# A change to a kernel

A Trainium2 kernel in Tile. Each change is traced through the code before it is run; then its result is given, and at the end why.

## The inputs

From the reference program:

~~~python
D_MODEL = 1024
BATCH = 1
SEQ = 512
DEPTH = 1
D_MIX = D_MODEL
W_CONF = D_MIX // 4
W_POOL = D_MIX // 4
W_SCONV = D_MIX // 4
W_ATTN = D_MIX - W_CONF - W_POOL - W_SCONV
CONF_WIDTH = 31
POOL_WINDOWS = (2, 4, 8, 16)
POOL_GROUP = W_POOL // len(POOL_WINDOWS)
SCONV_WIDTH = 3
ATTN_HEAD_DIM = 64
ATTN_HEADS = W_ATTN // ATTN_HEAD_DIM
ATTN_BLOCK = 128
SPLIT_SIZES = (W_CONF, W_CONF, W_POOL, W_SCONV, W_SCONV, W_SCONV, W_ATTN, W_ATTN, W_ATTN)
D_IN = sum(SPLIT_SIZES)
PEER_HEADS = 8
PEER_NKEYS = 128
PEER_EXPERTS = PEER_NKEYS * PEER_NKEYS
PEER_DKEY = 256
PEER_TOPK = 16
PEER_CHUNK = 128
DEEPNORM_ALPHA = (2 * DEPTH) ** 0.25
DEEPNORM_BETA = (8 * DEPTH) ** -0.25
LN_EPS = 1e-5
kernel_name = "hybrid_headgroup_peer_deepnorm"
_first_inputs = setup_inputs
_narrow_inputs = setup_inputs
~~~

The reference program's inputs, by name, type and shape:

~~~text
x: float32 [1, 512, 1024]
w_in: float32 [1, 1024, 2304]
conv_a_w: float32 [1, 31, 256]
conv_a_b: float32 [1, 256]
norm_a_g: float32 [1, 256]
norm_a_b: float32 [1, 256]
pool_w: float32 [1, 4, 64, 64]
pool_scale: float32 [1, 256]
conv_c_w: float32 [1, 3, 256]
w_out: float32 [1, 1024, 1024]
ln1_g: float32 [1, 1024]
ln1_b: float32 [1, 1024]
peer_wq: float32 [1, 1024, 2048]
peer_keys: float32 [1, 8, 2, 128, 128]
peer_u: float32 [1, 16384, 1024]
peer_v: float32 [1, 16384, 1024]
ln2_g: float32 [1, 1024]
ln2_b: float32 [1, 1024]
~~~

## The kernel

This version passes the check below. Parts that the changes do not touch are left out, as marked.

~~~python
from collections import deque
from contextlib import ExitStack
import numpy as np
import concourse.bass as bass
import concourse.tile as tile
from concourse import mybir
from concourse._compat import with_exitstack
F32 = mybir.dt.float32
FR = mybir.dt.float32r
F16 = mybir.dt.float16
BF = mybir.dt.bfloat16
I32 = mybir.dt.int32
U32 = mybir.dt.uint32
AF = mybir.ActivationFunctionType
OP = mybir.AluOpType
AX = mybir.AxisListType
PSUM = bass.MemoryType.PSUM
ALPHA = 2.0 ** 0.25
EPS = 1e-5
NEG = -1e30
T = 512
D = 1024
NI = 128
NB = T // 128
NH = 8
TOPK = 16
WINDOWS = (2, 4, 8, 16)
ROWLEN = [TOPK // (a + 1) for a in range(TOPK)]
START = np.concatenate([[0], np.cumsum(ROWLEN)[:-1]]).astype(np.float32)
NCAND = int(sum(ROWLEN))
ROWGROUPS = []
for _a in range(TOPK):
    if ROWGROUPS and ROWGROUPS[-1][2] == ROWLEN[_a]:
# ... lines 34 to 57 stand in the diff
    ntri = -(p[:, None] >= p[None, :]).astype(np.float32)
    mneg = (p[:, None] >= p[None, :]).astype(np.float32) * np.float32(NEG)
    nones = -np.ones((128, 128), np.float32)
    mean = np.full((128, 128), 1.0 / 256, np.float32)
    icnt = np.zeros((128, 2, 16), np.float32)
    for c in range(2):
        for h in range(2):
# ... lines 65 to 71 left out
    parts = dict(ident=ident, ntri=ntri, mneg=mneg, nones=nones, mean=mean, icnt=icnt.reshape(128, 32),
                 dstart=dstart, start=start, rank=rank, iota=iota)
    where, o = {}, 0
    for k, a in parts.items():
        where[k] = (o, a.shape[1])
        o += a.shape[1]
    return np.ascontiguousarray(np.concatenate(list(parts.values()), axis=1)), where
CST, WHERE = constants()
# ... lines 80 to 88 stand in the diff
    wts = ctx.enter_context(tc.tile_pool(name="wts", bufs=1))
    xtp = ctx.enter_context(tc.tile_pool(name="xtp", bufs=1))
    psw = ctx.enter_context(tc.tile_pool(name="psw", bufs=2, space=PSUM))
    dram = ctx.enter_context(tc.tile_pool(name="dram", bufs=1, space=bass.MemoryType.DRAM))
    def copy_act(o, i, scale=1.0):
        return act.activation(o, i, AF.Copy, scale=scale)
    def sub(o, a, b, eng=dve):
        eng.tensor_tensor(out=o, in0=a, in1=b, op=OP.subtract)
    def split(raw, hi, lo, eng=dve):
        copy_act(hi, raw)
        sub(lo, raw, hi.bitcast(F32), eng)
    def load_raw(src):
        raw = wts.tile([128, 8, 128], F32, name="wraw", bufs=3)
        sp.dma_start(raw, src)
        return raw
    def split_w(raw, eng=dve, where=wts, bufs=2):
        hi = where.tile([128, 8, 128], FR, name="whi", bufs=bufs)
        lo = where.tile([128, 8, 128], FR, name="wlo", bufs=bufs)
        split(raw, hi, lo, eng)
        return hi, lo
    def three_pass(ps, lhs, rhs, start, stop):
        (lh, ll), (rh, rl) = lhs, rhs
        pe.matmul(ps, lh, rh, start=start, stop=False)
        pe.matmul(ps, lh, rl, start=False, stop=False)
        pe.matmul(ps, ll, rh, start=False, stop=stop)
    def mm8(ps, w, xs, cols, ks=range(8)):
        for k in ks:
            three_pass(ps, (w[0][:, k, :], w[1][:, k, :]), (xs[0][:, k, cols], xs[1][:, k, cols]), k == 0, k == 7)
    ident = const.tile([128, 128], F32, name="ident")
    iota = const.tile([128, 128, 4], F16, name="iota")
    eps = const.tile([128, 1], F32, name="eps")
    one = const.tile([128, 1], F32, name="one")
    startc = const.tile([128, TOPK, TOPK], F16, name="startc")
    rankc = const.tile([128, TOPK, TOPK], F16, name="rankc")
    dstart = const.tile([128, TOPK], F32, name="dstart")
    i1T = const.tile([128, ND], F16, name="i1T")
# ... lines 125 to 137 stand in the diff
        fps = mixps.enter_context(tc.tile_pool(name="mps", bufs=1, space=PSUM))
        xh = mx.tile([128, 8, T], FR, name="bigh")
        xl = mx.tile([128, 8, T], FR, name="bigl")
        order = [2, 0, 12, 14, 16, 17, 3, 1, 13, 15, 4, 5, 10, 6, 11, 7, 8, 9]
        raws, splits = {}, {}
        def fetch(i):
            if i < len(order):
                raws[i] = load_raw(w_in[order[i]])
        def ready(i, eng=pool):
            if i in raws:
                splits[i] = split_w(raws.pop(i), eng)
        def ready_halves(i, eng):
            raw = raws.pop(i)
            splits[i] = [wts.tile([128, 8, 128], FR, name=n, bufs=2) for n in ("whi", "wlo")]
            for k in (slice(0, 4), slice(4, 8)):
                split(raw[:, k], *(t[:, k] for t in splits[i]), eng)
        xr = mx.tile([128, 8, T], F32, name="wo")
        def load_x(k):
            sp.dma_start(xr[:, k, :], xT[:, k, :])
        def split_x(k):
            split(xr[:, k, :], xh[:, k, :], xl[:, k, :])
        zero = mx.tile([128, T], BF, name="sp", bufs=1)
        dve.memset(zero, 0.0)
        wps = psw.tile([128, T], F32, name="w")
# ... lines 162 to 175 left out
        sp.dma_start(cva, conv_a)
        va = mx.tile([128, 4, 2], F32, name="va")
        sp.dma_start(va, vec_a)
        cs = mx.tile([128, NCS], F32, name="cs")
        sp.dma_start(cs, cst[:, :NCS])
        cs2 = mx.tile([128, CST.shape[1] - NCS], F32, name="ab", bufs=1)
        sp.dma_start(cs2, cst[:, NCS:])
        cvc = mx.tile([128, 2, 3], F32, name="cvc")
        sp.dma_start(cvc, conv_c)
        pw = mx.tile([128, 2, 128], F32, name="pw")
        pool.memset(pw, 0.0)
        for g in range(4):
            h = 64 * (g % 2)
            sp.dma_start(pw[h:h + 64, g // 2, h:h + 64], pool_w[g])
# ... lines 190 to 194 left out
        dve.tensor_copy(ident, cut("ident"))
        identb = mx.tile([128, 128], BF, name="identb")
        dve.tensor_copy(identb, cut("ident"))
        mneg = mx.tile([128, 128], BF, name="mneg")
# ... lines 199 to 203 left out
        ntri, nones, meanm = cut("ntri"), cut("nones"), cut("mean")
        tri = [mx.tile([128, 128], FR, name=n) for n in ("trir", "onesr")]
# ... lines 206 to 208 left out
        fills = deque()
        def soon(n, h):
            fills.insert(n, lambda: attn_p(h))
        def fill(n):
            for _ in range(n):
                if fills:
                    fills.popleft()()
        step = [0]
        begun = {}
        def begin(i):
            last = i == len(order) - 1
            ps = psw.tile([128, T], F32, name="w") if last else fps.tile([128, T], F32, name="b", bufs=3)
            mm8(ps, splits.pop(i), (xh, xl), slice(0, T))
            begun[i] = ps
        def project(n, consume):
# ... lines 224 to 227 left out
            ps = begun.pop(i)
# ... lines 229 to 238 left out
        def put(n, dst, c, scale=1.0):
            project(n, lambda ps: copy_act(dst[:, c, :], ps, scale=scale))
        def put_v(n, c):
            vT = mx.tile([128, T], F32, name="sg", bufs=2)
            project(n, lambda ps: copy_act(vT, ps))
# ... lines 244 to 249 left out
        OFF = [0, 512, 1024, 896]
        NK = [512, 384, 256, 128]
# ... lines 252 to 267 left out
        def attn_p(h):
            z, ab = att[h]
            s = mx.tile([128, 1280], F32, name="sp", bufs=1)
            dve.scalar_tensor_tensor(s, z[:, :1280], 0.0, ab, op0=OP.max, op1=OP.add)
            hi = mx.tile([128, 1280 - 128], FR, name="sh", bufs=1)
            lo = mx.tile([128, 1280 - 128], FR, name="ab", bufs=1)
# ... lines 274 to 279 left out
        def attn_s(h):
            z, s, hi, lo = att[h]
            for b in range(NB):
                for j in range(b, NB):
                    zb, cc = z[:, OFF[b] + 128 * (j - b):OFF[b] + NK[b]], slice(OFF[j], OFF[j] + NK[j])
                    last = j == NB - 1
# ... lines 286 to 348 left out
        def pool_in(n, c):
# ... lines 350 to 362 left out
            every = slice(0, 128)
# ... lines 364 to 391 left out
        for hf in range(2):
# ... lines 393 to 418 left out
        pm = fps.tile([128, T], F32, name="b", bufs=3)
# ... lines 420 to 422 left out
        for c in range(2):
            sub(hA[:, c, :], hA[:, c, :], pm)
            act.activation(sq[c], hA[:, c, :], AF.Square)
        ysp, wsp = {}, {}
        def y_split(k, y, hi, lo, eng=dve):
            copy_act(hi, y)
            sub(lo, y, hi.bitcast(F32), eng)
            ysp[k] = (hi, lo)
        def wo_split(k, eng=dve):
            raw = wo[0][:, k:k + 2, :]
            tiles = [wts.tile([128, 8, 128], FR, name=n, bufs=2).rearrange("p a c -> p (a c)").rearrange(
                "p (k c) -> p k c", k=2) for n in ("whi", "wlo")]
            split(raw, *tiles, eng)
            for i in range(2):
                wsp[k + i] = [t[:, i, :] for t in tiles]
        short_out(0, 0)
        attn_o(3)
        ylo = mx.tile([128, 2, T], FR, name="sh", bufs=1)
        for c in range(2):
            y_split(6 + c, qT[:, c, :], mx.tile([128, T], FR, name="pp", bufs=2), ylo[:, c, :], pool)
# ... lines 443 to 445 left out
        pv = fps.tile([128, T], F32, name="b", bufs=3)
# ... lines 447 to 449 left out
        act.activation(rs, pv, AF.Sqrt, bias=eps)
        dve.reciprocal(rs, rs)
        short_out(0, 1)
        yh = mx.tile([128, 8, T], FR, name="bigh")
        ylo = mx.tile([128, 2, T], FR, name="ua")
# ... lines 455 to 457 left out
        for c in range(2):
            dve.tensor_tensor(out=hA[:, c, :], in0=hA[:, c, :], in1=rs, op=OP.mult)
            act.activation(hA[:, c, :], hA[:, c, :], AF.Silu, bias=va[:, 2, c:c + 1], scale=va[:, 1, c:c + 1])
        mixps.close()
        fps = qctx.enter_context(tc.tile_pool(name="fps", bufs=1, space=PSUM))
        xb = mx.tile([128, 4, D], F32, name="bigl")
        lnr = [mx.tile([128, D], F32, name=n, bufs=1) for n in ("ab", "sp")]
        for b in range(NB):
            sp.dma_start(xb[:, b, :], x[128 * b:128 * b + 128, :])
        for i in range(2):
            sp.dma_start(lnr[i], ln[i:i + 1, :].to_broadcast([128, D]))
        hps = [0, 1]
        hraw = {h: load_raw(wq[h]) for h in (0, 1, 2)}
        hw = {}
        korder = (6, 7, 2, 3, 4, 5, 0, 1)
        first = [fps.tile([128, 512], F32, name="b", bufs=6) for _ in range(NB)]
        def mix_first(k):
            for b in range(NB):
                s = slice(128 * b, 128 * b + 128)
                three_pass(first[b], [y[:, s] for y in ysp[k]], wsp[k], k == korder[0], k == korder[-1])
        st = [mx.tile([128, 2, 6], F32, name="st", bufs=4) for _ in range(NB)]
        def add_half(b, hf, ps):
            cc = slice(512 * hf, 512 * hf + 512)
            r = xb[:, b, cc]
            dve.scalar_tensor_tensor(r, r, ALPHA, ps, op0=OP.mult, op1=OP.add)
            dve.bn_stats(st[b][:, hf, :], r)
# ... lines 484 to 490 left out
        for c in range(2):
            y_split(c, hA[:, c, :], yh[:, 4 + c, :], mx.tile([128, T], FR, name="sg", bufs=2))
# ... lines 493 to 495 left out
        wh = mx.tile([128, 8, 512], FR, name="kvh")
        wl = mx.tile([128, 8, 512], FR, name="wo")
        for k in (6, 2, 4, 0):
            split(wo[1][:, k:k + 2, :], wh[:, k:k + 2, :], wl[:, k:k + 2, :], dve if k in (6, 2) else pool)
        for h in hps:
            hw[h] = split_w(hraw[h], pool)
# ... lines 502 to 504 left out
        def mix_second(b):
            s = slice(128 * b, 128 * b + 128)
            ps = fps.tile([128, 512], F32, name="b", bufs=6)
            for i, k in enumerate(korder):
                three_pass(ps, [y[:, s] for y in ysp[k]], (wh[:, k, :], wl[:, k, :]), i == 0, i == 7)
            add_half(b, 1, ps)
            mvs[b] = mx.tile([128, 2], F32, name="mv", bufs=2)
            dve.bn_aggr(mvs[b], st[b].rearrange("p a b -> p (a b)"))
        def mix_norm(b):
            r, mv = xb[:, b, :], mvs.pop(b)
            sd = mx.tile([128, 1], F32, name="sd", bufs=2)
# ... lines 516 to 522 stand in the diff
            x1 = x1t.pop(b)
            for q in range(2):
                ps = fps.tile([128, 4, 128], F32, name="b", bufs=6)
# ... lines 526 to 542 stand in the diff
            mix_second(b)
            turn_x(b - 1)
            mix_norm(b)
        for h in hps:
            q_half(h, 0)
# ... lines 548 to 553 stand in the diff
        while ucount[0] <= min(b, NI - 1):
            uraw[ucount[0]] = load_raw(uT[ucount[0]])
            ucount[0] += 1
    def u_split(b, eng=dve, *where):
        while ucount[1] <= min(b, NI - 1):
# ... lines 559 to 565 stand in the diff
                gl[b] = ring[:, SG + b, :]
            else:
                gl[b] = mp.tile([128, ND], F32, name="gl", bufs=2)
            act.activation(gl[b], ps, AF.Gelu_apprx_tanh)
    def h_psum():
# ... lines 571 to 581 stand in the diff
    def ramp_owed(n):
        while n and ramp[2]:
            ramp_split()
# ... lines 585 to 591 stand in the diff
            if k == 0:
                ramp[1] = h_psum()
            h_part(b, ramp[1], [k])
            ramp[0] += 1
            if k == 7 and b not in extra:
                ramp[2] += 1
                if not keep:
                    ramp_owed(9)
    with ExitStack() as rctx:
        rt = rctx.enter_context(tc.tile_pool(name="rt", bufs=1, side="right"))
        keys = {}
        def keys_load(hp):
            if hp < 16:
                keys[hp] = rt.tile([128, 128], F32, name="keys", bufs=3)
                sp.dma_start(keys[hp], keysT[:, hp, :])
        for hp in range(3):
            keys_load(hp)
        bsA = rt.tile([128, NB, NH, TOPK], F32, name="bsA")
        i1A = rt.tile([128, NB, NH, TOPK], F32, name="i1A")
        i2A = rt.tile([128, NB, NH, TOPK], F32, name="i2A")
        pkz = [rt.tile([128, NB, TOPK + 1], F32, name=f"pkz{i}") for i in range(2)]
        i2z = [rt.tile([128, NB, TOPK + 1], F32, name=f"i2z{i}") for i in range(2)]
        for t in pkz + i2z:
            pool.memset(t[:, :, 0:1], 0.0)
        tops = {}
        def scores(hp, q):
            ps = fps.tile([128, NB, 128], F32, name="b", bufs=6)
            for b in range(NB):
                pe.matmul(ps[:, b, :], q[:, 128 * b:128 * b + 128], keys[hp], start=True, stop=True)
# ... lines 621 to 628 stand in the diff
                s8 = slice(8 * r8, 8 * r8 + 8)
                for b in range(NB):
                    dve.max(val[:, b, s8], src[:, b, :])
                for b in range(NB):
                    dve.max_index(idx[:, b, s8], val[:, b, s8], src[:, b, :])
                if r8 == 0:
                    for b in range(NB):
                        dve.match_replace(src[:, b, :], val[:, b, s8], src[:, b, :], -3e38)
        def route_a(hp, sc):
            h, half = divmod(hp, 2)
            if half == 0:
                tops[h] = (rt.tile([128, 2, NB, TOPK], F32, name="s_top", bufs=2),
                           rt.tile([128, 2, NB, TOPK], U32, name="i_top", bufs=2))
            s_top, i_top = tops[h]
            top16(s_top[:, half], i_top[:, half], sc)
            if half == 0:
                pool.tensor_scalar(pkz[h % 2][:, :, 1:], i_top[:, 0], 64.0, None, op0=OP.mult)
            else:
                pool.tensor_copy(i2z[h % 2][:, :, 1:], i_top[:, 1])
        def route_b(h):
            s_top, i_top = tops.pop(h)
            dl = rt.tile([128, 2, NB, TOPK], F32, name="dl", bufs=2)
            cand = rt.tile([128, NB, NCAND], F32, name="cand", bufs=2)
            for a, n, m in ROWGROUPS:
                s0 = int(START[a])
                pool.tensor_tensor(
                    out=cand[:, :, s0:s0 + n * m].rearrange("p t (a b) -> p t a b", a=n),
                    in0=s_top[:, 0, :, a:a + n][:, :, :, None].to_broadcast([128, NB, n, m]),
                    in1=s_top[:, 1, :, None, :m].to_broadcast([128, NB, n, m]), op=OP.add)
            for i, z in enumerate((pkz[h % 2], i2z[h % 2])):
                pool.tensor_tensor(out=dl[:, i], in0=z[:, :, 1:], in1=z[:, :, :TOPK], op=OP.subtract)
            pool.tensor_tensor(out=dl[:, 0], in0=dl[:, 0], in1=dstart[:, None, :].to_broadcast([128, NB, TOPK]), op=OP.add)
            return dl, cand
        def lookup(val, table, delta, dt=F32):
            ge = rt.tile([128, NB, TOPK, TOPK], F16, name="ge", bufs=2)
            dve.tensor_tensor(out=ge, in0=val[:, :, None, :].to_broadcast([128, NB, TOPK, TOPK]),
                              in1=table[:, None].to_broadcast([128, NB, TOPK, TOPK]), op=OP.is_ge)
            pr = rt.tile([128, NB, TOPK, TOPK], dt, name="pr", bufs=2)
            pool.tensor_tensor(out=pr, in0=ge, in1=delta[:, :, :, None].to_broadcast([128, NB, TOPK, TOPK]), op=OP.mult)
            return pr
        def add_up(dst, pr):
            with nc.allow_low_precision(reason="whole numbers below 2**14"):
                dve.tensor_reduce(out=dst, in_=pr.rearrange("p t a s -> p t s a"), axis=AX.X, op=OP.add)
        def add_half(dst, pr):
            n = TOPK // 2
            while n:
                o = pr[:, :, :n] if n > 1 else dst[:, :, None]
                dve.tensor_tensor(out=o, in0=pr[:, :, :n], in1=pr[:, :, n:2 * n], op=OP.add)
                n //= 2
        def route_c(h, dl, cand):
            pos = rt.tile([128, NB, TOPK], U32, name="pos", bufs=2)
            top16(bsA[:, :, h, :], pos, cand)
            pf = rt.tile([128, NB, TOPK], F16, name="pf", bufs=2)
            dve.tensor_copy(pf, pos)
            return dl, pf, lookup(pf, startc, dl[:, 0])
        def route_d(h, dl, pf, pr):
            pki = rt.tile([128, NB, TOPK], I32, name="pki", bufs=2)
            add_up(pki, pr)
            sti = rt.tile([128, NB, TOPK], I32, name="sti", bufs=2)
            dve.tensor_scalar(sti, pki, 63, None, op0=OP.bitwise_and)
            i1i = rt.tile([128, NB, TOPK], I32, name="i1i", bufs=2)
            dve.tensor_scalar(i1i, pki, 6, None, op0=OP.logical_shift_right)
            bf = rt.tile([128, NB, TOPK], F16, name="bf", bufs=2)
            sub(bf, pf, sti)
# ... lines 693 to 695 left out
            add_half(i2A[:, :, h, :], pr)
        def wq_load(hp):
            if hp < 16:
                hraw[hp] = load_raw(wq[hp])
        def wq_split(hp):
            if hp < 16:
# ... lines 702 to 709 stand in the diff
            if hp >= 14:
                extra.add(ucount[1])
                ramp_split(rt, 3)
            if hp < 16:
                ramp_fill(RFILL)
# ... lines 715 to 721 stand in the diff
        wq_load(3)
        wq_load(4)
        for hp in hps:
            sc[hp] = scores(hp, qs.pop(hp))
        wq_split(3)
        ramp_split()
        route_a(0, sc.pop(0))
        for hp in range(2, 17):
# ... lines 730 to 737 left out
            route_a(hp - 1, sc.pop(hp - 1))
            if hp < 16:
                sc[hp] = scores(hp, q)
# ... lines 741 to 745 left out
            else:
                h = hp // 2
                if h > 1:
                    route_e(h - 2, state.pop(h - 2))
                state[h - 1] = route_c(h - 1, *state[h - 1])
        ramp_fill(TFILL[0], True)
        gm = rt.tile([128, NB, 128], F32, name="sc", bufs=3)
        gh = gm.rearrange("p t (h k) -> p (t h) k", h=NH)
        bsv = bsA.rearrange("p t h k -> p (t h) k")
        every = [128, NB * NH, TOPK]
        sm = rt.tile([128, NB * NH], F32, name="sm")
        i1v = i1A.rearrange("p t h k -> p t (h k)")
        i2v = i2A.rearrange("p t h k -> p t (h k)")
        def turn(src):
            ps = fps.tile([128, T], F32, name="b", bufs=6)
            for b in range(SPT // 128, NB):
                pe.transpose(ps[:, 128 * b:128 * b + 128], src[:, b, :], ident)
            return ps[:, SPT:]
# ... lines 764 to 766 left out
        route_e(6, state.pop(6))
        sub(gh, bsv, bsv[:, :, 0:1].to_broadcast(every))
# ... lines 769 to 772 left out
        dve.tensor_reduce(out=sm, in_=gh, axis=AX.X, op=OP.add)
        dve.reciprocal(sm, sm)
        dve.tensor_tensor(out=gh, in0=gh, in1=sm[:, :, None].to_broadcast(every), op=OP.mult)
        ramp_owed(1)
        copy_act(i1T, turn(i1v))
        route_e(7, state.pop(7))
        gps = turn(gm)
        gf = rt.tile([128, NB, 128], F32, name="sc", bufs=3).rearrange("p t n -> p (t n)")[:, :ND]
        copy_act(gf, gps, scale=GSCALE)
        copy_act(gTh, gf)
        sub(gTl, gf, gTh)
        ramp_fill(TFILL[3], True)
# ... lines 785 to 800 stand in the diff
            return t[:, s].rearrange("p (g f) -> p g f", f=4)[:, :, None, :]
        B = where.tile([128, n4, 128, 4], F16, name="ohB", bufs=bufs)
        A = where.tile([128, n4, SG, 4], F16, name="ohA", bufs=bufs)
        Ag = where.tile([128, n4, 2 * SG, 4], F16, name="ohAg", bufs=bufs)
        every = [128, n4, SG, 4]
# ... lines 806 to 818 stand in the diff
            slot = (SG * q + i) % RB
# ... lines 820 to 847 stand in the diff
            vraw[b] = load_raw(v[128 * b:128 * b + 128, :].rearrange("p (a c) -> p a c", a=8))
    def v_split(b, eng=dve):
        if b < NI:
            if b < NI - 1:
                vh, vl = [mp2.tile([128, D], FR, name=n, bufs=2) for n in ("vh", "vl")]
            else:
                vh, vl = [wts.tile([128, 8, 128], FR, name=n, bufs=2).rearrange("p a c -> p (a c)") for n in ("whi", "wlo")]
            split(vraw.pop(b).rearrange("p a c -> p (a c)"), vh, vl, eng)
            vsp[b] = (vh, vl)
    def a_mul(b):
        if b < NI:
            af[b] = mp2.tile([128, ND], F32, name="af", bufs=2)
            dve.scalar_tensor_tensor(af[b], gl.pop(b), 1.0 / GSCALE, ring[:, b % RB, :], op0=OP.mult, op1=OP.mult)
    def a_high(b):
        if b < NI:
            A2[b] = mp2.tile([128, 2 * ND], FR, name="A2", bufs=2)
            copy_act(A2[b][:, :ND], af[b])
# ... lines 865 to 883 stand in the diff
            if tg == NG - 3:
# ... lines 885 to 1088 stand in the diff
    finish_d(t1, (0,))
    finish_r(t2)
    finish_c(t2)
def layout(inp):
    g = {k: np.asarray(a) for k, a in inp.items()}
    x = g["x"][0]
    r = {}
# ... lines 1096 to 1104 left out
    r["ln"] = np.concatenate([g[n] for n in ("ln1_g", "ln1_b", "ln2_g", "ln2_b")])
    r["wq"] = g["peer_wq"][0].reshape(8, 128, 16, 128).transpose(2, 1, 0, 3)
    r["keysT"] = g["peer_keys"][0].reshape(16, 128, 128).transpose(2, 0, 1)
    r["uT"] = g["peer_u"][0].reshape(128, 128, 8, 128).transpose(0, 3, 2, 1)
# ... lines 1109 to 1111 left out
def kernel(**inputs):
# ... lines 1113 to 1116 left out
    args = [nc.dram_tensor(f"in_{n}", a.shape, mybir.dt.from_np(a.dtype), kind="ExternalInput").ap()
            for n, a in arrays.items()]
    args.append(nc.dram_tensor("out_0", (T, D), F32, kind="ExternalOutput").ap())
# ... lines 1120 to 1122 left out
    return r.results[0]["out_0"].reshape(1, T, D)
~~~

## The check

Each version is built for the chip and then run in the instruction-level simulator with its race detector on. The run must end, and the outputs must be finite and agree with the reference within bounds. A version can fail by a data race, a semaphore race, a deadlock, NaN or inf, wrong values, a read of memory that it has not written, or a refusal by the build. The simulator fills memory that was never written with NaN and refuses most reads of bytes that still belong to an earlier tile. Tile gives a tile its slot at its first write; tiles of one tag take their slots in the order in which the code first writes them, while other ready work may be reordered; a deadlock over slots is found when the kernel is built.

## Change 1, to the kernel above

~~~diff
--- before.py
+++ after.py
@@ -34,24 +34,25 @@
         ROWGROUPS[-1][1] += 1
     else:
         ROWGROUPS.append([_a, 1, ROWLEN[_a]])
-SPT = 128
+SPT = 256
+NU = SPT // 128
 ND = T - SPT
 GSCALE = 4096.0
 SG = 32
 TG = 512 // SG
 NG = ND // TG
 NQ = NI // SG
-RB = 48
-RAMP = RB - SG
+RB = 64
+RAMP = 16
 RFILL = 3
 TFILL = (20, 12, 4, 2, 4)
-WG = (2, 1)
-WH = (2, 1)
-WV = 1
 NWARM = 11
-GC = (1, 2, 0)
-LEAD = 2 * SG - RB
 GA = 3
+NGAT = 8
+EH = 16
+SPW = (5, 3, 5)
+SPB = (14, 30, 32)
+GWIN = ((15, 31), (32, 62), (64, 94))
 def constants():
     p = np.arange(128)
     ident = np.eye(128, dtype=np.float32)
@@ -80,9 +81,8 @@
 NCS = WHERE["start"][0]
 @with_exitstack
 def hybrid_kernel(ctx, tc, cst, xT, x, w_in, conv_a, vec_a, pool_w, conv_c, w_out, ln,
-                  wq, keysT, uT, u, v, out, dbg=None):
+                  wq, keysT, uT, u, v, out):
     nc = tc.nc
-    dbg = dbg or {}
     act, dve, pe, pool, sp = nc.scalar, nc.vector, nc.tensor, nc.gpsimd, nc.sync
     ctx.enter_context(tc.manual_schedule())
     const = ctx.enter_context(tc.tile_pool(name="const", bufs=1))
@@ -125,13 +125,13 @@
     i2T = const.tile([128, ND], F16, name="i2T")
     gTh = const.tile([128, ND], F16, name="gTh")
     gTl = const.tile([128, ND], F16, name="gTl")
-    idx0 = const.tile([128, 128], I32, name="idx0")
-    gs0 = const.tile([128, 128], F32, name="gs0")
-    x1T = (xtp.tile([128, 8, T], FR, name="x1Th"), xtp.tile([128, 8, T], FR, name="x1Tl"))
-    x1s = xtp.tile([128, D], F32, name="x1s")
+    x1Td = tuple(xtp.tile([128, 8, ND], FR, name=n) for n in ("x1Tdh", "x1Tdl"))
+    x1s = [xtp.tile([128, D], F32, name=f"x1s{i}") for i in range(NU)]
     x1d = dram.tile([128, NB, D], F32, name="x1d")
     qctx = ctx.enter_context(ExitStack())
     qsp = qctx.enter_context(tc.tile_pool(name="qsp", bufs=2, side="right"))
+    x1Ts = tuple(qsp.tile([128, 8, SPT], FR, name=n, bufs=1) for n in ("x1Tsh", "x1Tsl"))
+    x1T = (x1Ts, x1Td)
     with ExitStack() as fctx:
         mx = fctx.enter_context(tc.tile_pool(name="mx", bufs=1))
         mixps = fctx.enter_context(ExitStack())
@@ -516,7 +516,7 @@
             act.activation(sd, mv[:, 1:2], AF.Sqrt, bias=eps)
             dve.scalar_tensor_tensor(r, r, mv[:, 0:1], lnr[0], op0=OP.subtract, op1=OP.mult)
             dve.reciprocal(sd, sd)
-            x1 = x1s if b == 0 else r
+            x1 = x1s[b] if b < NU else r
             dve.scalar_tensor_tensor(x1, r, sd, lnr[1], op0=OP.mult, op1=OP.add)
             x1t[b] = x1
         def turn_x(b):
@@ -526,17 +526,18 @@
                 for i in range(4):
                     k = 4 * q + i
                     pe.transpose(ps[:, i, :], x1[:, 128 * k:128 * k + 128], ident)
-                hi = x1T[0][:, 4 * q:4 * q + 4, 128 * b:128 * b + 128]
+                c = 128 * b % SPT
+                hi, lo = [t[:, 4 * q:4 * q + 4, c:c + 128] for t in x1T[b // NU]]
                 copy_act(hi, ps)
-                sub(x1T[1][:, 4 * q:4 * q + 4, 128 * b:128 * b + 128], ps, hi.bitcast(F32))
-            if b > 0:
+                sub(lo, ps, hi.bitcast(F32))
+            if b >= NU:
                 act.dma_start(x1d[:, b, :], x1)
         hq = {}
         def q_half(h, hf):
             if hf == 0:
                 hq[h] = fps.tile([128, T], F32, name="b", bufs=6)
             cc = slice(256 * hf, 256 * hf + 256)
-            mm8(hq[h][:, cc], hw[h], x1T, cc)
+            mm8(hq[h][:, cc], hw[h], x1T[hf], slice(0, 256))
         mix_second(0)
         mix_norm(0)
         for b in range(1, NB):
@@ -548,6 +549,9 @@
         turn_x(NB - 1)
     mp = ctx.enter_context(tc.tile_pool(name="mp", bufs=1))
     ring = mp.tile([128, RB, ND], F32, name="ring")
+    idxs = [mp.tile([128, 128], I32, name=f"idx{i}") for i in range(NU)]
+    gss = [mp.tile([128, 128], F32, name=f"gs{i}") for i in range(NU)]
+    idxT = mp.tile([128, SPT], I32, name="idxT")
     usplit, uraw, gl = {}, {}, {}
     ucount = [0, 0]
     def u_load(b):
@@ -559,7 +563,7 @@
             usplit[ucount[1]] = split_w(uraw.pop(ucount[1]), eng, *where)
             ucount[1] += 1
     def h_part(b, ps, ks):
-        mm8(ps, usplit[b], x1T, slice(SPT, T), ks)
+        mm8(ps, usplit[b], x1Td, slice(0, ND), ks)
         if ks[-1] == 7:
             usplit.pop(b)
             if b < RAMP:
@@ -571,11 +575,10 @@
         return psw.tile([128, 512], F32, name="w")[:, :ND]
     def h_block(b):
         h_part(b, h_psum(), range(8))
-    dense = "noexp" not in dbg
     ramp = [0, None, 0]
     extra = set()
     def ramp_split(*where):
-        if dense and ucount[1] < RAMP:
+        if ucount[1] < RAMP:
             u_load(ucount[1])
             u_split(ucount[1], pool, *where)
             u_load(ucount[1])
@@ -585,7 +588,7 @@
             ramp[2] -= 1
             n -= 1
     def ramp_fill(n, keep=False):
-        for _ in range(n if dense else 0):
+        for _ in range(n):
             b, k = divmod(ramp[0], 8)
             if b == ucount[1]:
                 return
@@ -621,8 +624,6 @@
             keys_load(hp + 3)
             sc = rt.tile([128, NB, 128], F32, name="sc", bufs=3)
             copy_act(sc, ps)
-            if "sc" in dbg:
-                sp.dma_start(dbg["sc"][:, hp], sc)
             return sc
         def top16(val, idx, src):
             for r8 in range(2):
@@ -702,8 +703,10 @@
                 hw[hp] = split_w(hraw.pop(hp), pool, rt, 3)
         def q_proj(hp):
             ps = fps.tile([128, T], F32, name="b", bufs=6)
-            mm8(ps, hw.pop(hp), x1T, slice(0, T))
-            q = qsp.tile([128, T], F32, name="qs", bufs=2)
+            w = hw.pop(hp)
+            for hf in range(2):
+                mm8(ps[:, 256 * hf:256 * hf + 256], w, x1T[hf], slice(0, 256))
+            q = rt.tile([128, T], F32, name="qs", bufs=2)
             copy_act(q, ps)
             return q
         def ramp_more(hp):
@@ -715,7 +718,7 @@
         sc, state, qs = {}, {}, {}
         for h in hps:
             q_half(h, 1)
-            qs[h] = qsp.tile([128, T], F32, name="qs", bufs=2)
+            qs[h] = rt.tile([128, T], F32, name="qs", bufs=2)
             copy_act(qs[h], hq[h])
             if h == 0:
                 wq_split(2)
@@ -785,16 +788,16 @@
         copy_act(i2T, turn(i2v))
         ramp_owed(9)
         ramp_fill(TFILL[4])
-        if "g" in dbg:
-            sp.dma_start(dbg["g"], gm)
-            sp.dma_start(dbg["i1"], i1v)
-            sp.dma_start(dbg["i2"], i2v)
-        dve.scalar_tensor_tensor(idx0, i1v[:, 0, :], 128.0, i2v[:, 0, :], op0=OP.mult, op1=OP.add)
-        dve.tensor_copy(gs0, gm[:, 0, :])
+        ef = rt.tile([128, NU, 128], F32, name="ef")
+        dve.scalar_tensor_tensor(ef, i1v[:, :NU, :], 128.0, i2v[:, :NU, :], op0=OP.mult, op1=OP.add)
+        eps_ = fps.tile([128, T], F32, name="b", bufs=6)
+        for i in range(NU):
+            dve.tensor_copy(idxs[i], ef[:, i, :])
+            pe.transpose(eps_[:, 128 * i:128 * i + 128], ef[:, i, :], ident)
+            dve.tensor_copy(gss[i], gm[:, i, :])
+        dve.tensor_copy(idxT, eps_[:, :SPT])
     qctx.close()
-    if "noexp" in dbg:
-        return
-    def g_hot(q, tg, where, bufs, eng=dve):
+    def g_hot(q, tg, where, bufs):
         s = slice(tg * TG, tg * TG + TG)
         n4 = TG // 4
         def four(t):
@@ -806,13 +809,14 @@
         def hot_a():
             dve.tensor_tensor(out=A, in0=four(i1T).to_broadcast(every),
                               in1=iota[:, None, SG * q:SG * q + SG, :].to_broadcast(every), op=OP.is_equal)
-            eng.tensor_tensor(out=Ag[:, :, SG:, :], in0=A, in1=four(gTl).to_broadcast(every), op=OP.mult)
         def hot_h():
             dve.tensor_tensor(out=Ag[:, :, :SG, :], in0=A, in1=four(gTh).to_broadcast(every), op=OP.mult)
+        def hot_l():
+            dve.tensor_tensor(out=Ag[:, :, SG:, :], in0=A, in1=four(gTl).to_broadcast(every), op=OP.mult)
         def hot_b():
             dve.tensor_tensor(out=B, in0=four(i2T).to_broadcast([128, n4, 128, 4]),
                               in1=iota[:, None].to_broadcast([128, n4, 128, 4]), op=OP.is_equal)
-        return (hot_a, hot_b, hot_h), (q, tg, B, Ag)
+        return (hot_b, hot_a, hot_h, hot_l), (q, tg, B, Ag)
     def ring_parts(q):
         i = 0
         while i < SG:
@@ -820,28 +824,13 @@
             n = min(SG - i, RB - slot)
             yield i, slot, n
             i += n
-    def g_sum(q, tg, B, Ag, ps):
-        for t in range(TG):
-            g, f = divmod(t, 4)
-            pe.matmul(ps[:, t, :], B[:, g, :, f], Ag[:, g, :SG, f], start=True, stop=False)
-            pe.matmul(ps[:, t, :], B[:, g, :, f], Ag[:, g, SG:, f], start=False, stop=True)
+    def g_token(q, tg, B, Ag, ps, t):
+        g, f = divmod(t, 4)
+        pe.matmul(ps[:, t, :], B[:, g, :, f], Ag[:, g, :SG, f], start=True, stop=False)
+        pe.matmul(ps[:, t, :], B[:, g, :, f], Ag[:, g, SG:, f], start=False, stop=True)
+    def g_out(q, tg, ps):
         for i, slot, n in ring_parts(q):
             copy_act(ring[:, slot:slot + n, tg * TG:tg * TG + TG].rearrange("p s t -> p t s"), ps[:, :, i:i + n])
-    def g_half(q, tg, B, Ag, half):
-        ps = psw.tile([128, TG // 2, 2, SG], F32, name="w")
-        t0 = half * TG // 2
-        for t in range(TG // 2):
-            g, f = divmod(t0 + t, 4)
-            pe.matmul(ps[:, t].rearrange("p a b -> p (a b)"), B[:, g, :, f], Ag[:, g, :, f], start=True, stop=True)
-        adds = []
-        for i, slot, n in ring_parts(q):
-            dst = ring[:, slot:slot + n, tg * TG + t0:tg * TG + t0 + TG // 2].rearrange("p s t -> p t s")
-            copy_act(dst, ps[:, :, 0, i:i + n])
-            adds.append((dst, ps[:, :, 1, i:i + n]))
-        def add():
-            for dst, low in adds:
-                dve.tensor_tensor(out=dst, in0=low, in1=dst, op=OP.add)
-        return add
     vraw, vsp, A2, af = {}, {}, {}, {}
     def v_load(b):
         if b < NI:
@@ -865,19 +854,12 @@
     def a_low(b):
         if b < NI:
             sub(A2[b][:, ND:], af.pop(b), A2[b][:, :ND].bitcast(F32))
-    def v_tile(b, i):
-        (vh, vl), a = vsp[b], A2[b]
-        t0, acc = tiles[i]
-        c = t0 - SPT
-        for hf in range(2):
-            cc = slice(512 * hf, 512 * hf + 512)
-            three_pass(acc[hf], (a[:, c:c + 128], a[:, ND + c:ND + c + 128]), (vh[:, cc], vl[:, cc]), b == 0, b == NI - 1)
     with tc.tile_pool(name="gps", bufs=4, space=PSUM) as gps, tc.tile_pool(name="gsb", bufs=1) as gsb:
         ahead = deque()
         NGH = 8 * RAMP - ramp[0] - 6
         for tg in range(NG + GA):
             if tg < NG:
-                make, mm = g_hot(0, tg, gsb, GA + 1, dve if tg < 2 else pool)
+                make, mm = g_hot(0, tg, gsb, GA + 1)
                 for f in make:
                     f()
                 ahead.append(mm)
@@ -885,204 +867,251 @@
                 v_load(0)
                 v_load(1)
             if tg >= GA:
-                g_sum(*ahead.popleft(), gps.tile([128, TG, SG], F32, name="g"))
+                mm = ahead.popleft()
+                ps = gps.tile([128, TG, SG], F32, name="g")
+                for t in range(TG):
+                    g_token(*mm, ps, t)
+                g_out(*mm[:2], ps)
                 ramp_fill((tg - GA + 1) * NGH // NG - (tg - GA) * NGH // NG)
     mp2 = ctx.enter_context(tc.tile_pool(name="mp2", bufs=1))
     dots = mp2.tile([128, 128], F32, name="dots")
     coef = mp2.tile([128, 128], F32, name="coef")
-    def gather(table, idx, j):
-        t = mp2.tile([128, D], F32, name="gat", bufs=4)
-        pool.indirect_dma_start(out=t, out_offset=None, in_=table,
-                                in_offset=bass.IndirectOffsetOnAxis(ap=idx[:, j:j + 1], axis=0))
-        return t
-    gats = {}
-    def sparse_u(i, idx, xs, j):
-        junk = mp2.tile([128, D], BF, name="junk", bufs=1)
-        dve.scalar_tensor_tensor(junk, gats.pop(("u", i, j)), 1.0, xs, op0=OP.mult, op1=OP.mult, accum_out=dots[:, j:j + 1])
-    def sparse_act(gs, j0, n):
-        s = slice(j0, j0 + n)
-        act.activation(coef[:, s], dots[:, s], AF.Gelu_apprx_tanh)
-        pool.tensor_tensor(out=coef[:, s], in0=coef[:, s], in1=gs[:, s], op=OP.mult)
-    def sparse_v(i, idx, f, j):
-        t = gats.pop(("v", i, j))
-        if j == 0:
-            dve.tensor_scalar(f, t, coef[:, 0:1], None, op0=OP.mult)
-        else:
-            dve.scalar_tensor_tensor(f, t, coef[:, j:j + 1], f, op0=OP.mult, op1=OP.add)
-    lnp = []
-    def load_ln2():
-        for i in range(2):
-            t = wts.tile([128, 8, 128], F32, name="wraw", bufs=3).rearrange("p a c -> p (a c)")
-            sp.dma_start(t, ln[2 + i:3 + i, :].to_broadcast([128, D]))
-            lnp.append(t)
+    coefT = mp2.tile([128, 4, 32], F32, name="coefT")
+    expand = mp2.tile([128, 4, EH, 32], F32, name="expand")
+    pacc = ctx.enter_context(tc.tile_pool(name="pacc", bufs=1, space=PSUM))
+    tiles = [(t0, [pacc.tile([128, 512], F32, name=f"acc{t0}_{hf}") for hf in range(2)]) for t0 in range(SPT, T, 128)]
+    facc = [pacc.tile([128, 512], F32, name=f"facc{hf}") for hf in range(2)]
+    hbank, gbank = [psw.tile([128, 512], F32, name="w") for _ in range(2)]
+    gats, gq, sparse = {}, deque(), deque()
+    held = [0]
+    def pull():
+        while gq and held[0] < NGAT:
+            kind, i, j = gq.popleft()
+            t = mp2.tile([128, D], F32, name="gat", bufs=NGAT)
+            table, idx = (u, idxs[i][:, j:j + 1]) if kind == "u" else (v, idxT[:, 128 * i + j:128 * i + j + 1])
+            pool.indirect_dma_start(out=t, out_offset=None, in_=table,
+                                    in_offset=bass.IndirectOffsetOnAxis(ap=idx, axis=0))
+            gats[kind, i, j] = t
+            held[0] += 1
+    def sparse_u(i, j):
+        t = gats.pop(("u", i, j))
+        dve.scalar_tensor_tensor(t, t, 1.0, x1s[i], op0=OP.mult, op1=OP.mult, accum_out=dots[:, j:j + 1])
+        held[0] -= 1
+    def sparse_act(i):
+        act.activation(coef, dots, AF.Gelu_apprx_tanh)
+        dve.tensor_tensor(out=coef, in0=coef, in1=gss[i], op=OP.mult)
+    def sparse_turn():
+        ps = hbank[:, 256:384]
+        pe.transpose(ps, coef, ident)
+        copy_act(coefT.rearrange("p a b -> p (a b)"), ps)
+    def sparse_expand(k):
+        pool.memset(expand, 0.0)
+        flat = expand.rearrange("p a b c -> p a (b c)")
+        copy_act(flat[:, :, EH * k:EH * k + 33 * (EH - 1) + 1:33], coefT[:, :, EH * k:EH * k + EH])
+    def sparse_v(i, r):
+        ts = [gats.pop(("v", i, 32 * j + r)) for j in range(4)]
+        for hf in range(2):
+            for j in range(4):
+                pe.matmul(facc[hf][32 * j:32 * j + 32, :], expand[:, j, r % EH, :], ts[j][:, 512 * hf:512 * hf + 512],
+                          start=r == 0, stop=r == 31)
+        held[0] -= 4
     fin = {}
     def finish_a(key, f, x1):
-        r = mp2.tile([128, D], F32, name="gat", bufs=4)
         fs = mp2.tile([128, 4], F32, name="fs", bufs=4)
         sums, mean, sd = fs[:, 0:2], fs[:, 2:3], fs[:, 3:4]
         for hf in range(2):
             cc = slice(512 * hf, 512 * hf + 512)
-            dve.scalar_tensor_tensor(r[:, cc], x1[:, cc], ALPHA, f[hf], op0=OP.mult, op1=OP.add,
+            dve.scalar_tensor_tensor(x1[:, cc], x1[:, cc], ALPHA, f[hf], op0=OP.mult, op1=OP.add,
                                      accum_out=sums[:, hf:hf + 1])
         dve.tensor_scalar(mean, sums[:, 0:1], sums[:, 1:2], -1.0 / D, op0=OP.add, op1=OP.mult)
         junk = mp2.tile([128, D], BF, name="junk", bufs=1)
-        act.activation(junk, r, AF.Square, bias=mean, accum_out=sd)
-        fin[key] = (r, x1, mean, sd)
+        act.activation(junk, x1, AF.Square, bias=mean, accum_out=sd)
+        fin[key] = (x1, mean, sd)
     def finish_s(key):
         sd = fin[key][-1]
         act.activation(sd, sd, AF.Sqrt, scale=1.0 / D, bias=eps)
     def finish_b(key):
-        r, y, mean, sd = fin[key]
-        dve.scalar_tensor_tensor(y, r, mean, lnp[0], op0=OP.add, op1=OP.mult)
-        fin[key] = (y, sd)
+        r, mean, sd = fin[key]
+        dve.scalar_tensor_tensor(r, r, mean, lnp[0], op0=OP.add, op1=OP.mult)
     def finish_r(key):
-        r, sd = fin[key]
+        r, mean, sd = fin[key]
         dve.reciprocal(sd, sd)
     def finish_c(key, halves=(0, 1)):
-        r, sd = fin[key]
+        r, mean, sd = fin[key]
         for hf in halves:
             cc = slice(512 * hf, 512 * hf + 512)
             dve.scalar_tensor_tensor(r[:, cc], r[:, cc], sd, lnp[1][:, cc], op0=OP.mult, op1=OP.add)
             sp.dma_start(out[key:key + 128, cc], r[:, cc])
     def finish_d(key, halves=(0, 1)):
-        r, sd = fin[key]
+        r, mean, sd = fin[key]
         cc = slice(512 * halves[0], 512 * halves[-1] + 512)
         copy_act(r[:, cc], r[:, cc], scale=sd)
         for hf in halves:
             cc = slice(512 * hf, 512 * hf + 512)
             pool.tensor_tensor(out=r[:, cc], in0=r[:, cc], in1=lnp[1][:, cc], op=OP.add)
             sp.dma_start(out[key:key + 128, cc], r[:, cc])
-    facc = mp2.tile([128, D], F32, name="facc")
-    sparse, gq = deque(), deque()
-    units = [(0, idx0, gs0, x1s, 128)]
-    W = 32
-    for i, idx, gs, xs, n in units:
-        for g in range(n // W + 1):
-            for j in range(W):
-                if g * W < n:
-                    gq.append(("u", i, idx, W * g + j))
-                    sparse.append((1, lambda i=i, idx=idx, xs=xs, j=W * g + j: sparse_u(i, idx, xs, j)))
-                if g > 0:
-                    gq.append(("v", i, idx, W * (g - 1) + j))
-                    sparse.append((1, lambda i=i, idx=idx, j=W * (g - 1) + j: sparse_v(i, idx, facc, j)))
-            if g * W < n:
-                sparse.append((0, lambda gs=gs, g=g: sparse_act(gs, W * g, W)))
-        nsp = len(sparse)
-    def pull():
-        if gq:
-            kind, i, idx, j = gq.popleft()
-            gats[(kind, i, j)] = gather(u if kind == "u" else v, idx, j)
+    def add_u(i, j):
+        gq.append(("u", i, j))
+        sparse.append((1, lambda: sparse_u(i, j)))
+    def add_v(i, r):
+        for j in range(4):
+            gq.append(("v", i, 32 * j + r))
+        sparse.append((4, lambda: sparse_v(i, r)))
+        if r == EH - 1:
+            sparse.append((0, lambda: sparse_expand(1)))
+    def add_act(i):
+        sparse.append((0, lambda: sparse_act(i)))
+    def add_turn():
+        sparse.append((0, sparse_turn))
+        sparse.append((0, lambda: sparse_expand(0)))
+    for j in range(128):
+        add_u(0, j)
+    add_act(0)
+    for k in range(32):
+        for j in range(4):
+            add_u(1, 4 * k + j)
+        if k == 0:
+            add_turn()
+        add_v(0, k)
+    add_act(1)
+    sparse.append((0, lambda: finish_a(0, facc, x1s[0])))
+    for k in range(32):
+        if k == 0:
+            add_turn()
+        add_v(1, k)
+    sparse.append((0, lambda: finish_a(128, facc, x1s[1])))
+    debt = [0]
     def work(n):
-        for _ in range(n):
-            if sparse:
-                used, f = sparse.popleft()
-                f()
-                if used:
-                    pull()
-    pacc = ctx.enter_context(tc.tile_pool(name="pacc", bufs=1, space=PSUM))
-    tiles = [(t0, [pacc.tile([128, 512], F32, name=f"acc{t0}_{hf}") for hf in range(2)]) for t0 in range(SPT, T, 128)]
+        debt[0] += n
+        while sparse and debt[0] > 0:
+            used, f = sparse.popleft()
+            f()
+            debt[0] -= used
+            pull()
+    quota = [SPW[0]] * SPB[0] + [SPW[1]] * (SPB[1] - SPB[0]) + [SPW[2]] * (SPB[2] - SPB[1])
+    done, last = sum(quota), NI - 6 - len(quota)
+    for i in range(last):
+        quota.append((512 - done) * (i + 1) // last - (512 - done) * i // last)
+    pull()
     v_split(0)
     a_mul(0)
     a_high(0)
     a_low(0)
     ramp_fill(100)
-    for _ in range(3):
-        pull()
     groups = deque((q, tg) for q in range(1, NQ) for tg in range(NG))
-    hot = deque()
-    small, large = deque(), deque()
-    halves = [0]
+    hot, ready_g, cur = deque(), deque(), [None, None, 0]
     def hot_next():
         if groups:
-            (hot_a, hot_b, hot_h), mm = g_hot(*groups.popleft(), mp2, 2, pool)
-            small.extend(((mm[:2], hot_a), (mm[:2], hot_h)))
-            large.append((mm[:2], hot_b))
-            hot.append(mm)
-    def piece(queue):
-        if queue:
-            queue.popleft()[1]()
-    def next_half():
-        mm, half = hot[0], halves[0] % 2
-        for queue in (small, large):
-            while queue and queue[0][0] == mm[:2]:
-                piece(queue)
-        add = g_half(*mm, half)
-        if half:
-            hot.popleft()
+            make, mm = g_hot(*groups.popleft(), mp2, 2)
+            hot.extend((mm[:2], f) for f in make)
+            ready_g.append(mm)
+    def hot_work(n):
+        for _ in range(n):
+            if hot:
+                hot.popleft()[1]()
+    owed = [0]
+    def g_step():
+        if owed[0] <= 0:
+            return
+        owed[0] -= 1
+        if cur[0] is None:
+            cur[0], cur[1], cur[2] = ready_g.popleft(), gbank.rearrange("p (t s) -> p t s", s=SG), 0
+            while hot and hot[0][0] == cur[0][:2]:
+                hot_work(1)
             hot_next()
-        halves[0] += 1
-        return add
+        g_token(*cur[0], cur[1], cur[2])
+        cur[2] += 1
+        if cur[2] == TG:
+            g_out(*cur[0][:2], cur[1])
+            cur[0] = None
+    window = {}
+    for q, (lo, hi) in enumerate(GWIN, 1):
+        for i in range(lo, hi):
+            window[i] = ND * (i - lo + 1) // (hi - lo) - ND * (i - lo) // (hi - lo)
+    def v_tile(b, i, slots):
+        (vh, vl), a = vsp[b], A2[b]
+        t0, acc = tiles[i]
+        c = t0 - SPT
+        lhs = (a[:, c:c + 128], a[:, ND + c:ND + c + 128])
+        for hf in range(2):
+            cc = slice(512 * hf, 512 * hf + 512)
+            rhs = (vh[:, cc], vl[:, cc])
+            for p, (x, y) in enumerate(((0, 0), (0, 1), (1, 0))):
+                pe.matmul(acc[hf], lhs[x], rhs[y], start=b == 0 and p == 0, stop=b == NI - 1 and p == 2)
+                slots()
+    def h_run(b, slots):
+        ps = hbank[:, :ND]
+        (wh, wl) = usplit.pop(b)
+        for k in range(8):
+            for p, (w, x) in enumerate(((wh, 0), (wh, 1), (wl, 0))):
+                pe.matmul(ps, w[:, k, :], x1Td[x][:, k, :], start=k == 0 and p == 0, stop=k == 7 and p == 2)
+                slots()
+        gl[b] = mp2.tile([128, ND], F32, name="gl", bufs=2)
+        act.activation(gl[b], ps, AF.Gelu_apprx_tanh)
+    hot_next()
+    hot_next()
     for b in range(NI - 2):
         run_h = RAMP <= b + 1 < NI - 1
-        fill_g = LEAD - 1 <= b % SG < SG - 1 and b < NI - SG
-        if b == 0:
-            hot_next()
-            hot_next()
+        n = window.get(b, 0)
+        total = 36 if run_h else 12
+        seen = [0, 0]
+        def slots():
+            seen[0] += 1
+            k = n * seen[0] // total
+            while seen[1] < k:
+                seen[1] += 1
+                owed[0] += 1
+                g_step()
         if b + 2 >= RAMP:
-            u_split(b + 2, pool if fill_g else dve)
+            u_split(b + 2)
             u_load(b + 4)
         if not run_h:
             a_mul(b + 1)
-        if fill_g:
-            piece(large)
-        v_split(b + 1, pool if fill_g else dve)
+        v_split(b + 1)
         v_load(b + 2)
-        work(WG[b % len(WG)] if fill_g else WH[0] if run_h else WV)
+        if n:
+            hot_work(2)
+        if b < len(quota):
+            work(quota[b])
         if run_h:
-            h_block(b + 1)
+            h_run(b + 1, slots)
             a_mul(b + 1)
         a_high(b + 1)
         if b == NI - 3:
-            h_block(NI - 1)
+            h_run(NI - 1, lambda: None)
         for i in range(len(tiles)):
-            v_tile(b, i)
-            adds = [next_half() for _ in range(GC[i] if fill_g else 0)]
+            v_tile(b, i, slots)
             if i == 0:
-                if fill_g:
-                    piece(small)
                 a_low(b + 1)
-            if i == 0 and run_h and not fill_g:
-                work(WH[1])
-            if fill_g:
-                for add in adds:
-                    add()
-                if i == 0:
-                    piece(large)
-                if i == 1:
-                    piece(small)
-                    piece(small)
-            elif b % SG == LEAD - 2 and i < 2:
-                piece(small)
-                piece(large)
-                piece(small)
+                if n:
+                    hot_work(2)
         if b == NI - 6:
             work(1000)
-        if b == NI - 4:
-            finish_a(0, [facc[:, :512], facc[:, 512:]], x1s)
-    def load_x1(i, t):
+    lnp = []
+    for i in range(2):
+        t = wts.tile([128, 8, 128], F32, name="wraw", bufs=3).rearrange("p a c -> p (a c)")
+        sp.dma_start(t, ln[2 + i:3 + i, :].to_broadcast([128, D]))
+        lnp.append(t)
+    xres = []
+    for i in range(len(tiles)):
+        t = mp2.tile([128, D], F32, name="gat", bufs=NGAT)
         sp.dma_start(t, x1d[:, tiles[i][0] // 128, :])
-        return t
-    load_ln2()
-    xres = [load_x1(0, mp2.tile([128, D], F32, name="gat", bufs=4))]
-    finish_b(0)
+        xres.append(t)
     a_mul(NI - 1)
     v_split(NI - 1)
     a_high(NI - 1)
     a_low(NI - 1)
-    finish_s(0)
-    finish_r(0)
-    for i, n in ((1, "whi"), (2, "wlo")):
-        xres.append(load_x1(i, wts.tile([128, 8, 128], F32, name=n, bufs=2).rearrange("p a c -> p (a c)")))
-    finish_d(0)
-    t0, t1, t2 = [t for t, acc in tiles]
-    for i in range(3):
+    for key in (0, 128):
+        finish_s(key)
+        finish_b(key)
+        finish_r(key)
+        finish_d(key)
+    t1, t2 = [t for t, acc in tiles]
+    for i in range(2):
         for b in (NI - 2, NI - 1):
-            v_tile(b, i)
+            v_tile(b, i, lambda: None)
         finish_a(tiles[i][0], tiles[i][1], xres[i])
         finish_s(tiles[i][0])
-        if i == 1:
-            finish_r(t0)
-            finish_d(t0)
         finish_b(tiles[i][0])
     finish_r(t1)
     finish_c(t1, (1,))
~~~

### Trace

1. The diff, hunk by hunk.
- Constants: `SPT` 128 to 256, `ND` = 256, `NG` = 16, `RB` = 64, `RAMP` still 16, new pacing tables.
- `x1T` becomes a sparse pair `x1Ts` in `qsp` and a dense pair `x1Td` in `xtp`; `x1s` becomes two tiles; `turn_x`, `q_half`, `q_proj` and `h_part` are re-indexed.
- `idxs` and `gss` move to `mp`; `qs` moves to `rt`; `idxT` and `ef` are new.
- `g_hot` returns four pieces; `g_sum` and `g_half` become `g_token` and `g_out`.
- Sparse V moves from VectorE to TensorE through `coefT`, `expand`, `facc`; `gat` has 8 slots, paced by `held`.
- `hbank` and `gbank` hold the two `w` slots. `h_run`, `v_tile`, `g_step` and `window` replace the fill scheme. The tail handles four row blocks.

2. `x1T` indexing. For b = 0, 1, 2, 3, `x1T[b // NU]` is Ts, Ts, Td, Td and `c` is 0, 128, 0, 128. `q_half(h, 0)` reads Ts after b = 0 and 1 were turned, and half 1 reads Td after `turn_x(NB - 1)`. `x1d` is written for b = 2, 3, and the tail reads `tiles[i][0] // 128` = 2, 3. This closes.

3. Indices. `ef` = 128·i1 + i2 stays below 16384, exact in fp32. `eps_` receives two transposes in columns 0–255, and `idxT` copies exactly `eps_[:, :SPT]`. `idxT[p, 128*i + j]` is pick p of token j, while `idxs[i][:, j]` is pick j of each token. The two gather forms want exactly these.

4. The expansion. `flat` has 512 columns per `a`; positions are 16k + 33i for i = 0..15. For k = 1 the last is 16 + 495 = 511, in bounds. Row i, column i + 16k receives `coefT[:, a, 16k + i]`. `sparse_v(i, r)` uses row `r % EH`, so column r alone is nonzero, giving token 32j + r. The second expansion is queued right after r = 15. The values are right.

5. `facc`. Each matmul writes partitions 32j..32j+31 with `start=r == 0`. The Trainium skill's PSUM page says `first_mm` clears bits over the bank and only the quadrants written, so four groups open in one bank in different quadrants do not disturb each other. Tile column starts 0/32/64/96 are permitted. The other 31 columns accumulate zeros onto their tokens.

6. PSUM banks. `acc` takes 4, `facc` 2, `psw` 2, total 8; `gps` has closed. Does the unfinished ramp tile collide with `hbank`? `NGH = 8 * RAMP - ramp[0] - 6` leaves six steps of block 15, whose tile was opened at its k = 0, so `ramp_fill(100)` takes no third tile. `hbank` and `gbank` are first written later, when the ramp tiles are free.

7. `hbank` has two users: `h_run` in columns 0–255 and `sparse_turn` in 256–383. A transpose marked as a first matmul clears the bits of the whole bank. Could it fall inside an open h group? `sparse_turn` runs only from `work`, before `h_run`; inside `h_run`, `slots` reaches only `g_step`, which uses `gbank`. It closes. In `gbank` each token's pair of matmuls is adjacent, so no open group loses bits.

8. Ring timing. `slots` is called 24 + 12 = 36 times with `total` = 36, so each window delivers 256 tokens exactly.
- q = 1 writes slots 32–63 during b = 15..30. `gl[15]` in slot 47 was read by `a_mul(15)` at b = 14, and `a_mul(32)` is at b = 31.
- q = 2 writes slots 0–31 from b = 32; `a_mul(31)` was at b = 30. It ends at b = 61 before `a_mul(64)` at 63.
- q = 3 runs b = 64..93, after `a_mul(63)` at 62 and before `a_mul(96)` at 95.

9. Gather slots. `held` never passes 8, and `gq` has the same order as `sparse`. A `sparse_v` needs the four entries at the front, which the eight cover. Uses total 128 + 128 + 4·64 = 512, matching the quota, and `work(1000)` flushes the rest at b = 122. `finish_a(0)` precedes the next unit's `start=True` on `facc`.

10. The one-hot tiles have `bufs` = 2. Starting group c calls `hot_next()`, which queues group c + 2. Can its `hot_b` be written while c is still being read? In q = 1 there are 16 tokens and four pieces per trip, so c is finished first. In q = 2 there are 8 or 9 tokens per trip and still up to four pieces, so the pieces run ahead.

11. By hand with local groups of q = 2, totals after b = 32, 33, ...: 8, 17, 25, 34, 42, 51, 59, 68.
- Group 3 starts at token 49, the 7th of nine at b = 37, slot 28, before the middle `hot_work(2)`. That call emits `hot_b` of group 5.
- Groups 3 and 4 hold the two `ohB` slots. Group 3's last token, 64, is the 5th of nine at b = 39, slot 20, inside `h_run(40)`.
- `h_run(40)` needs the low half from `u_split(40)`, a VectorE subtraction written at b = 38, after that `hot_b`.

If VectorE had to keep the written order, `hot_b` would wait for token 64, token 64 for the subtraction, and the subtraction would stand behind `hot_b`: a deadlock.

12. Does the order hold? Under the stated check, a tile takes its slot at its first write, first writes keep their order within one tag, and other ready work may be reordered. The `u_split(40)` subtraction belongs to another tag and does not depend on `hot_b`, so it may go first; token 64 then issues and the slot frees. `tc.manual_schedule()` may restrict this, and its effect is not printed. The suspicion stays open as the main risk.

13. SBUF in the main loop, KiB per partition: ring 64, `gat` 32, `wts` 28, `x1Td` 16, `vh`/`vl` 16, `x1s` 8, `expand` 8, `ohB` 8, `ohAg` 4, `ohA` 2, `A2` 4, `af` 2, `gl` 2, `junk` 2, indices and gates 3, `dots`/`coef`/`coefT` 1.5, const about 4.8. The sum is about 205.4 KiB, or about 210,300 bytes, against about 208 KiB (212,992 bytes) on the skill's SBUF page. It fits narrowly; small padded tiles add well under 1 KiB.

14. The tail. `lnp` takes two `wraw` slots after the last u and v loads; `xres` takes two `gat` slots after all gathers; `fs` has four slots for four keys. `finish_b` comes after `lnp` is loaded. `finish_a` overwrites `x1s[i]` in place after every `sparse_u(i, ·)`. `h_run(127)` precedes `v_split(127)`, which reuses `whi`/`wlo`. All writers precede readers.

15. Weighing: values, banks, ring order and space close. The riskiest new access is the early `hot_b` of group c + 2 into two slots, which deadlocks only if VectorE's written order is binding. The stated freedom to move other ready work closes it, with real doubt because of `manual_schedule`. The forecast is a pass, with a deadlock over the `ohB` slots as the principal alternative.

Verdict before the run: it passes the check (chance of passing: 60 in 100).

### Result

The version deadlocked.

~~~text
DeadlockException: Deadlock detected!
Tile wraw_7829 (needed by I-7830, InstDMACopy from kernel.py::102) is waiting for a slot of tag 'wraw' (without tag= or offset=, a tile's tag is its name) of pool 'wts' (bufs=3); all of that tag's slots are held by wraw_7631, wraw_7745, wraw_7751.
Tile ohB_7805 (needed by I-7813, InstTensorTensor from kernel.py::817) is waiting for a slot of tag 'ohB' (without tag= or offset=, a tile's tag is its name) of pool 'mp2' (bufs=2); all of that tag's slots are held by ohB_7419, ohB_7616.
Tile gat_7866 (needed by I-7869, InstDMACopy from kernel.py::892) is waiting for a slot of tag 'gat' (without tag= or offset=, a tile's tag is its name) of pool 'mp2' (bufs=8); all of that tag's slots are held by gat_7642, gat_7647, gat_7652, gat_7754, gat_7840, gat_7845, gat_7850, gat_7862.
If the tiles on a line above must be live at the same time, raise bufs= for their tag or give some of them another tag.
  line 1149, in kernel: with tile.TileContext(nc) as tc:
~~~

## Trying a fix

Step 11 found this fault: `ohB_7805` is group 5's tile, `I-7813` its `hot_b`, and `ohB_7419` and `ohB_7616` belong to groups 3 and 4. The written VectorE order binds, contrary to step 12. The waits on `wraw` and `gat` follow. Group c + 2 must be queued after group c's last token.

~~~diff
--- before.py
+++ after.py
@@ -1019,9 +1019,9 @@
             while hot and hot[0][0] == cur[0][:2]:
                 hot_work(1)
-            hot_next()
         g_token(*cur[0], cur[1], cur[2])
         cur[2] += 1
         if cur[2] == TG:
             g_out(*cur[0][:2], cur[1])
+            hot_next()
             cur[0] = None
     window = {}
~~~

Every piece of group c + 2 is now written after all tokens of group c, so its slot waits only on earlier instructions. Two groups stay in `ready_g`, and the flush at a group's start still completes late pieces. Space is unchanged, whereas a third `ohB` slot would add 4 KiB to about 205.4 of 208. The deadlock may have hidden a fault in the never-simulated sparse path or in the tail, so the pass is likely rather than certain. Chance of passing: 73 in 100.

The patched version passed the check.

The run confirms that `ohB` no longer deadlocks and that the hidden fault feared in the forecast did not appear; the patched version was not run on a chip. The patch cures the fault. With `bufs` at 2, the `ohB` of group c + 2 needs the slot of group c, which is free only after c's last token. "Two groups stay in `ready_g`" is false: after `ready_g.popleft()` one stays until the group ends.

## Why change 1 failed

Where written order binds, the first write of a tile that reuses a slot has to stand, on its own engine, ahead of nothing that the last read of the slot's old tile still needs. Here that read, token 64, needs the subtraction only through TensorE's order, because it is written behind matmuls of `h_run(40)` that read the low half. The check gives a tile its slot at its first write; that the build deadlocked, and passed once the call was moved, bears out that the written order was binding, which fits `tc.manual_schedule()`. Before the change, `next_half` called `hot_next()` only after both halves of a group had been issued.

On a chip. The build stops while the instructions are being ordered, so no program exists and nothing reaches a chip.

The trace in hindsight. Step 12 went wrong; step 11 had already found the loop, and its totals recount correctly. Step 12 said the subtraction "belongs to another tag and does not depend on `hot_b`, so it may go first". It treated permission to reorder ready work as a promise, although the kernel prints `ctx.enter_context(tc.manual_schedule())`.

The removed code offered a second sign: there `hot_next()` stood under `if half:`, after `hot.popleft()`. The new `g_step` moved that call to the group's start and kept `bufs` at 2. Step 10 saw the pieces run ahead but did not compare this. Its claim for q = 1 holds, since 16 tokens per trip let each group end within its trip.

Step 15 therefore closed the risk on a freedom that the check's text permits but does not promise to this schedule.

To carry over. When a change paces the producer of a tag with a fixed number of slots separately from its reader in a kernel under `tc.manual_schedule()`, check that each new first write is written after the last read of the tile whose slot it needs. If it is not, check that no remaining read depends, directly or through the order of another engine, on an instruction behind that write on the same engine.
